# A change to a kernel

A Trainium2 kernel in raw Bass. Each change is traced through the code before it is run; then its result is given, and at the end why.

## The inputs

From the reference program:

~~~python
D_MODEL = 1024
BATCH = 1
SEQ = 512
DEPTH = 1
CTX_LEN = 256
GRID_W = 64
RET_HEADS = 8
RET_DK = 64
RET_DV = 64
QK_WIDTH = RET_HEADS * RET_DK
RET_WIDTH = RET_HEADS * RET_DV
RET_CHUNK = 128
ROPE_PAIRS_PER_AXIS = RET_DK // 4
ROPE_BASE = 10000.0
FNET_GROUPS = 4
FNET_GROUP_DIM = 128
FNET_WIDTH = FNET_GROUPS * FNET_GROUP_DIM
MIX_WIDTH = RET_WIDTH + FNET_WIDTH
Q_OFF = 0
K_OFF = Q_OFF + QK_WIDTH
V_OFF = K_OFF + QK_WIDTH
G_OFF = V_OFF + RET_WIDTH
F_OFF = G_OFF + RET_WIDTH
IN_WIDTH = F_OFF + FNET_WIDTH
PEER_HEADS = 8
PEER_D_KEY = 256
PEER_N_KEYS = 128
PEER_N_EXPERTS = PEER_N_KEYS * PEER_N_KEYS
PEER_TOPK = 16
PEER_BLOCK = 128
N_MOD = 6
EPS = 1e-6
kernel_name = 'hybrid_retention_fnet_peer_dit_layer'
_drawn_inputs = setup_inputs
def setup_inputs(seed: int = 0) -> dict:
    key = jax.random.key(seed)
    ks = jax.random.split(key, 24)
    f32 = jnp.float32
    def nrm(k, shape, scale):
        return jax.random.normal(k, shape, f32) * scale
    def gain(k, shape):
        return 1.0 + 0.05 * jax.random.normal(k, shape, f32)
    base_decay = -(5.0 + jnp.arange(RET_HEADS, dtype=f32)) * np.float32(np.log(2.0))
    return {
        'x': nrm(ks[0], (BATCH, SEQ, D_MODEL), 1.0),
        'c': nrm(ks[1], (BATCH, D_MODEL), 1.0),
        'ctx': nrm(ks[2], (BATCH, CTX_LEN, D_MODEL), 1.0),
        'c_ctx': nrm(ks[3], (D_MODEL,), 1.0),
        'w_ada': nrm(ks[4], (DEPTH, D_MODEL, N_MOD * D_MODEL), 0.5 * D_MODEL ** -0.5),
        'b_ada': nrm(ks[5], (DEPTH, N_MOD * D_MODEL), 0.01),
        'norm_pre_mix': gain(ks[6], (DEPTH, D_MODEL)),
        'norm_post_mix': gain(ks[7], (DEPTH, D_MODEL)),
        'w_in': nrm(ks[8], (DEPTH, D_MODEL, IN_WIDTH), D_MODEL ** -0.5),
        'ret_decay_fwd': base_decay[None, :] + nrm(ks[9], (DEPTH, RET_HEADS), 0.05),
        'ret_decay_bwd': base_decay[None, :] + nrm(ks[10], (DEPTH, RET_HEADS), 0.05),
        'ret_norm_gain': gain(ks[11], (DEPTH, RET_WIDTH)),
        'w_out': nrm(ks[12], (DEPTH, MIX_WIDTH, D_MODEL), MIX_WIDTH ** -0.5),
        'norm_pre_ffn': gain(ks[13], (DEPTH, D_MODEL)),
        'norm_post_ffn': gain(ks[14], (DEPTH, D_MODEL)),
        'peer_w_query': nrm(ks[15], (DEPTH, D_MODEL, PEER_HEADS * PEER_D_KEY), D_MODEL ** -0.5),
        'peer_sub_keys_1': nrm(ks[16], (DEPTH, PEER_N_KEYS, PEER_D_KEY // 2), (PEER_D_KEY // 2) ** -0.5),
        'peer_sub_keys_2': nrm(ks[17], (DEPTH, PEER_N_KEYS, PEER_D_KEY // 2), (PEER_D_KEY // 2) ** -0.5),
        'peer_u': nrm(ks[18], (DEPTH, PEER_N_EXPERTS, D_MODEL), D_MODEL ** -0.5),
        'peer_v': nrm(ks[19], (DEPTH, PEER_N_EXPERTS, D_MODEL), D_MODEL ** -0.5),
    }
def setup_inputs(seed=0):
    import zlib
    import numpy as np
    out = dict(_drawn_inputs(seed))
    spreads = {}
    factors = {'norm_post_ffn': 3.984}
    for name, (base, spread) in spreads.items():
        noise = np.random.default_rng([zlib.crc32(name.encode()), seed]).standard_normal(out[name].shape)
        drawn = base * np.exp(spread * noise) if base else spread * noise
        out[name] = jnp.asarray(drawn.astype(out[name].dtype))
    for name, factor in factors.items():
        out[name] = (out[name] * factor).astype(out[name].dtype)
    return out
~~~

## The kernel

This version passes the check below. Parts that the changes do not touch are left out, as marked.

~~~python
from contextlib import ExitStack
import math
import numpy as np
import concourse.bass as bass
from concourse import mybir
F32 = mybir.dt.float32
F32R = mybir.dt.float32r
U32 = mybir.dt.uint32
F16 = mybir.dt.float16
ALU = mybir.AluOpType
ACT = mybir.ActivationFunctionType
AX = mybir.AxisListType.X
P = 128
D = 1024
KC = D // P
N = 512
TB = N // P
# ... lines 18 to 21 left out
DH = 64
PAIRS = HEADS // 2
W512 = 512
GROUPS = 4
EPS = 1e-6
PH = 8
TOPK = 16
CAND = 64
PICKS = PH * TOPK
KEYS = 128
EB = 128
NEG = -3.0e38
RAW = 4
SPLIT = 4
PART_RING = 4
OUT_UNITS = ((0, 2), (0, 3), (1, 2), (1, 3), (0, 0), (0, 1), (1, 0), (1, 1))
Q_BANKS = (0, 1)
ND = 384
# ... lines 40 to 45 stand in the diff
EXP_AT = PART_A - 3
REST_DVE = PART_A + 2
PART_END = PART_A + STEPS // 7 * 8 + STEPS % 7
CHUNK = 64
CHUNK_STEPS = CHUNK // TOK_STEP
CHUNKS = ND // CHUNK
GRP = 8
GROUPS_V = EB // GRP
BUFS = 2
U_RING = 4
V_RING = 4
G_RING = 6
G_EARLY = 9
W_SCALE = 2.0 ** 14
# ... lines 60 to 67 left out
FIRST_W_AT = (EB - 9, EB - 7, EB - 4)
# ... lines 69 to 72 left out
def act_rows(b):
# ... lines 74 to 77 left out
    if b >= EB:
        return 1 if b < EB + V_ACT else 0
    late = PICKS - V_ACT - FIRST_ROWS - STEPS - 3 * (PART_END - PART_A - STEPS)
    return share(late, b - STORED_AT, EB - STORED_AT)
def mix_rows(b):
    return share(PICKS, b - MIX_V, EB - 4 - MIX_V) if MIX_V <= b < EB - 4 else 0
# ... lines 84 to 89 left out
def gathers_at():
    third = sum(SEARCH_ROWS[2])
    used = [19 + 5 * k // 4 for k in range(third)] + [34 + k for k in range(sum(SEARCH_ROWS[3]))]
    used += [PART_A - 2] * EARLY_ROWS + [b for b in range(PART_A, EB + V_ACT) for _ in range(act_rows(b))]
    first = []
    for k in range(PICKS):
        due = max(14 + k, used[k] - 5)
        behind = row_behind(k)
        first.append(due if behind is None else max(due, used[behind] + 2))
    return [[k for k in range(PICKS) if first[k] == b] for b in range(REST_DVE)]
C_C, C_BADA, C_NPM, C_NPF, C_POST, C_RET, C_DECP, C_DECH, C_END = 0, 16, 64, 72, 80, 96, 100, 108, 124
ROPE_KINDS = 6
def plan_units():
# ... lines 103 to 105 left out
    units += [("out", half * W512, j) for half, j in OUT_UNITS]
    units += [("q", c * P, 0) for c in range(2 * PH)]
    return units
def build(nc, x, ctxt, cols, w_ada, w_in, w_out, w_q, keys, u_t, u_nat, v_nat, rope, dft, dft_small, ident_in,
# ... lines 110 to 113 left out
    with es:
        def sem(name):
            return es.enter_context(nc.semaphore(name))
# ... lines 117 to 132 left out
        def small(name, shape, dt=F32):
            size = 4 * int(np.prod(shape))
            t = at(name, small_at[0], shape, dt)
            small_at[0] += -(-size // 64) * 64
            assert small_at[0] <= 229344
            return t
# ... lines 139 to 147 left out
        xs = at("xs", rC, [TB, D])
        dft_raw = at("dft_raw", rC, [2 * TB, N])
        x2 = at("x2", rC, [TB, D])
        ada_w = [at(f"ada_w{k}", rE + 8 * K * k if k < 4 else rF + 8 * K * (k - 4), [2 * D]) for k in range(KC)]
        mod_rows = at("mod_rows", rI, [2 * D])
        part_w = [at(f"part_w{i}", (rJ + 8 * K, rJ + 12 * K, rI + 8 * K, rI + 12 * K)[i], [D]) for i in range(PART_RING)]
        part_acc = [at(f"part_acc{g}", (rH if g < 2 else rF) + 4 * K * (g % 2), [D]) for g in range(4)]
        diag = at("diag", rG + 8 * K, [2, D])
# ... lines 156 to 158 left out
        gg_both = at("gg_both", rB + 8 * K, [2, D])
        gg_last = at("gg_last", rH + 4 * K, [D])
        raw = at("raw", rD, [RAW, D])
        blk_raw = [at(f"blk_raw{i}", (rD, rD + 4 * K, rC, rC + 4 * K)[i], [D]) for i in range(U_RING)]
        g_buf = at("g_buf", rD + 8 * K, [2, ND])
        row_at = (rH, rJ, rJ + 12 * K, rD + 12 * K, rC + 8 * K, rC + 12 * K, rJ + 8 * K, rE + 22 * K, rE + 26 * K)
        rows = [at(f"rows{i}", row_at[i], [D]) for i in range(G_EARLY)]
        ws_hi = [at(f"ws_hi{i}", rE + 8 * K * i, [D], F32R) for i in range(SPLIT)]
        ws_lo = [at(f"ws_lo{i}", rE + 8 * K * i + 4 * K, [D], F32R) for i in range(SPLIT)]
# ... lines 168 to 170 left out
        picks = at("picks", rE + 16 * K, [3, TB, PICKS])
# ... lines 172 to 174 left out
        cx = at("cx", rJ + 8 * K, [CB, D])
# ... lines 176 to 181 left out
        coef_hi = at("coef_hi", rE + 19 * K, [V_RING, ND], F32R)
        coef_lo = at("coef_lo", rE + 25 * K, [V_RING, ND], F32R)
        vs_hi = [at(f"vs_hi{i}", (rJ + 4 * K, rE, rE + 8 * K, rA + 16 * K)[i], [D], F32R) for i in range(V_RING)]
        vs_lo = [at(f"vs_lo{i}", (rJ + 4 * K, rE, rE + 8 * K, rA + 16 * K)[i] + 4 * K, [D], F32R) for i in range(V_RING)]
# ... lines 186 to 201 left out
        xn2 = at("xn2", rG, [TB, D])
        out_tmp = at("out_tmp", rF, [TB, D])
# ... lines 204 to 208 left out
        cpf = at("cpf", rB + 5 * K, [2, PICKS])
        cp_at = at("cp_at", rB + 6 * K, [5, PICKS], U32)
        w_stage = at("w_stage", rF, [2, EB, CHUNK])
        grp_g = at("grp_g", rF, [BUFS, GRP, ND])
        grp_w = at("grp_w", rF + 24 * K, [BUFS, CHUNKS, GRP, CHUNK])
        x2_back = at("x2_back", rI, [TB, D])
        fin = at("fin", rA, [TB, D])
        fin_sq = at("fin_sq", rD, [D])
        colp = small("colp", [C_END])
        ident = small("ident", [P])
        rope_sb = small("rope_sb", [TB, ROPE_KINDS, 32])
        csil = small("csil", [KC, 2])
        ones = small("ones", [P])
        mod2 = small("mod2", [4, KC])
        mod2_a = small("mod2_a", [KC])
        keys_sb = small("keys_sb", [2, KEYS])
        dfs_raw = small("dfs_raw", [2, P])
        dfs_hi = small("dfs_hi", [2, P], F32R)
        dfs_lo = small("dfs_lo", [2, P], F32R)
        mod_a = small("mod_a", [KC, 2])
        mod_b = small("mod_b", [KC, 2])
        mod_t = small("mod_t", [KC, 2])
        ss = small("ss", [8])
        rs = small("rs", [8])
        blocks = small("blocks", [P])
        lg = small("lg", [24])
        lgt = small("lgt", [6, 24])
        ck_pos = small("ck_pos", [2, CB])
        ck_dec = small("ck_dec", [2, CB, HEADS])
        delta = small("delta", [P])
        r_fwd = small("r_fwd", [P])
        r_bwd = small("r_bwd", [P])
        pos_rows = small("pos_rows", [2, P])
        chunk_dec = small("chunk_dec", [2, PAIRS])
        iota_b = small("iota_b", [P], F16)
# ... lines 244 to 247 left out
        cp = small("cp", [PICKS], U32)
        sm = small("sm", [TB * PH])
        ids = small("ids", [PICKS], U32)
        sp_w = small("sp_w", [PICKS])
        sp_act = small("sp_act", [PICKS])
        sp_coef = small("sp_coef", [PICKS])
        guard = small("guard", [1])
        junk = at("junk", rJ + 4 * K, [D])
        full2 = at("full2", rI, [2, N])
        junk2 = at("junk2", rB, [2, D])
        ps = es.enter_context(nc.psum_tensor("ps", [P, 8, 512], F32))
# ... lines 259 to 292 left out
        y_whole, ysq_done, yms_done, yrt_done, yrs_done, y_scaled = (
            sem("y_whole"), sem("ysq_done"), sem("yms_done"), sem("yrt_done"), sem("yrs_done"), sem("y_scaled"))
# ... lines 295 to 302 left out
        x2_out, x2_in, h2_done, ids_done = (
            sem("x2_out"), sem("x2_in"), sem("h2_done"), sem("ids_done"))
        rows_in = [sem(f"rows_in{i}") for i in range(G_EARLY)]
        rows_used, sp_w_done, sp_gelu, sp_coef_done = (
            sem("rows_used"), sem("sp_w_done"), sem("sp_gelu"), sem("sp_coef_done"))
        g_out = [sem("g_out0"), sem("g_out1")]
        cur_done, oh_done, w_mm, w_evac = sem("cur_done"), sem("oh_done"), sem("w_mm"), sem("w_evac")
        w_stored = [sem("w_stored0"), sem("w_stored1")]
        v_hi, v_lo, coef_done, coef_r, coef_l, v_mm = (
# ... lines 312 to 318 stand in the diff
            src = dram_k[kind].rearrange("(c p) n -> p c n", p=P)
            if kind == "q":
                return src[:, :, c0:c0 + P]
            return src[:, 2 * j:2 * j + 2, c0:c0 + W512]
        def unit_dst(n):
            t = raw[:, n % RAW, :]
            return t.rearrange("p (c n) -> p c n", c=KC if units[n][0] == "q" else 2)
        def slot(n):
            return n % 2 if 16 <= n < 20 else n % SPLIT
# ... lines 328 to 346 left out
        def _(sp):
            def load_unit(n):
                if n >= RAW:
                    sp.wait_ge(split_lo, n - RAW + 1)
                sp.dma_start(unit_dst(n), unit_src(n)).then_inc(raw_in[n % RAW], 16)
            def load_part(u):
                if u == 0:
                    sp.wait_ge(tr_done, 2 * KC)
                if u >= PART_RING:
                    sp.wait_ge(part_done, u - PART_RING + 1)
                g, kc = divmod(u, KC)
                sp.dma_start(part_w[u % PART_RING][:], w_ada[kc * P:(kc + 1) * P, (2 + g) * D:(3 + g) * D],
                             ).then_inc(part_in[u % PART_RING], 16)
            sp.dma_start(xs[:], x.rearrange("(b p) d -> p b d", p=P)).then_inc(x_in, 16)
            sp.dma_start(cx[:], ctxt.rearrange("(b p) d -> p b d", p=P)).then_inc(cx_in, 16)
            for kc in range(KC):
                sp.dma_start(ada_w[kc][:], w_ada[kc * P:(kc + 1) * P, 0:2 * D]).then_inc(ada_in[kc], 16)
            for n in range(n_units):
                if n == 8:
                    sp.dma_start(dft_raw[:], dft).then_inc(dft_in, 16)
                if n == 20 + RAW:
                    sp.wait_ge(dft_l, 4)
                    sp.dma_start(x2[:], x.rearrange("(b p) d -> p b d", p=P)).then_inc(x_again, 16)
# ... lines 370 to 373 left out
            sp.wait_ge(xn_done, 10)
            sp.dma_start(x2_dram.rearrange("(b p) d -> p b d", p=P), x2[:]).then_inc(x2_out, 16)
            def load_u(b):
                if b >= U_RING:
                    sp.wait_ge(u_lo, b - U_RING + 1)
                sp.dma_start(blk_raw[b % U_RING][:], u_t[b:b + 1, :, :].rearrange("a p n -> p (a n)"),
                             ).then_inc(blk_in[b % U_RING], 16)
            def store_w(chunk, piece):
                e = EB // CHUNK_STEPS
                dst = w_dram[chunk:chunk + 1, :, :].rearrange("a p n -> p (a n)")
                sp.dma_start(dst[:, piece * (e * CHUNK):(piece + 1) * (e * CHUNK)],
                             w_stage[:, chunk % 2, piece * e:(piece + 1) * e, :].rearrange("p b t -> p (b t)"),
                             ).then_inc(w_stored[chunk % 2], 16)
            def load_v(b):
                if b >= U_RING:
                    sp.wait_ge(v_lo, b - U_RING + 1)
                else:
                    sp.wait_ge(u_lo, EB - U_RING + b + 1)
                sp.dma_start(blk_raw[b % U_RING][:], v_nat[b * P:(b + 1) * P, :]).then_inc(blk_in[b % U_RING], 16)
            sp.wait_ge(split_lo, n_units - 3)
            load_u(0)
            sp.wait_ge(split_lo, n_units - 2)
            load_u(1)
            sp.wait_ge(x2_out, 16)
# ... lines 398 to 400 left out
            for b in range(EB):
                if b + U_RING < EB:
                    load_u(b + U_RING)
                else:
                    load_v(b + U_RING - EB)
                q = spreads_after(b)
                for _ in range(b >= PART_END or q is not None and q >= CHUNK_STEPS):
                    if stored < CHUNKS * CHUNK_STEPS:
                        if stored % CHUNK_STEPS == 0:
                            sp.wait_ge(w_evac, 2 * CHUNK_STEPS * (stored // CHUNK_STEPS + 1))
                        store_w(stored // CHUNK_STEPS, stored % CHUNK_STEPS)
                        stored += 1
            assert stored == CHUNKS * CHUNK_STEPS
            for half in range(2):
                sp.wait_ge(w_stored[half], 16 * CHUNK_STEPS * (CHUNKS // 2))
            for b in range(U_RING, EB):
                if b == 3 * U_RING:
# ... lines 418 to 426 stand in the diff
                      allow_small_or_imprecise_dtypes=True).then_inc(iotas, 1)
            pool.iota(iota_k[:], [[1, TOPK]], base=0, channel_multiplier=0,
                      allow_small_or_imprecise_dtypes=True).then_inc(iotas, 1)
            pool.iota(ck_pos[:, 0, :], [[-P, CB]], base=NCTX - 1, channel_multiplier=-1,
                      allow_small_or_imprecise_dtypes=True).then_inc(iotas, 1)
            pool.iota(ck_pos[:, 1, :], [[P, CB]], base=0, channel_multiplier=1,
                      allow_small_or_imprecise_dtypes=True).then_inc(iotas, 1)
            pool.iota(delta[:], [[1, P]], base=0, channel_multiplier=-1,
                      allow_small_or_imprecise_dtypes=True).then_inc(iotas, 1)
# ... lines 436 to 457 left out
            def gather(k):
                if row_behind(k) is not None:
                    pool.wait_ge(rows_used, row_behind(k) + 1)
                pool.indirect_dma_start(rows[row_slot(k)][:], None, u_nat if k < PICKS else v_nat,
                                        bass.IndirectOffsetOnAxis(ids[:, k % PICKS:k % PICKS + 1], 0),
                                        ).then_inc(rows_in[row_slot(k)], 16)
            begun = False
            placed = gathers_at()
            for b, due in enumerate(placed):
                rest(b)
                for k in due:
                    if not begun:
                        pool.wait_ge(ids_done, 1)
                        pool.wait_ge(x2_out, 16)
                        begun = True
# ... lines 473 to 483 stand in the diff
            act.dma_start(ident[:], ident_in).then_inc(ident_ld, 16)
            act.dma_start(rope_sb[:], rope).then_inc(rope_in, 16)
            act.dma_start(dfs_raw[:], dft_small).then_inc(tail_in, 16)
            act.dma_start(keys_sb[:], keys).then_inc(tail_in, 16)
            act.wait_ge(cols_in, 16)
            act.activation(csil[:].rearrange("p c t -> p (c t)"), colp[:, C_C:C_BADA], ACT.Silu).then_inc(silu_done, 1)
            act.activation(lgt[:, 0, :], colp[:, C_DECP:C_END], ACT.Exp).then_inc(lg_act, 1)
            act.wait_ge(lg_step, 1)
            act.activation(lgt[:, 2, :], lgt[:, 1, :], ACT.Ln).then_inc(lg_act, 1)
            def squares(srcs, to, first):
                for m, (src, bank) in enumerate(srcs):
                    if first + m:
                        act.wait_ge(sq_done, first + m)
                    act.activation(junk[:] if to is None else to, src, ACT.Square,
                                   accum_out=ss[:, bank:bank + 1]).then_inc(sq_done, 1)
# ... lines 499 to 503 left out
            act.activation(rs[:, 0:6], ss[:, 0:6], ACT.Sqrt).then_inc(rt_done, 1)
            act.wait_ge(ckd_done, 4)
            act.activation(ck_dec[:], ck_dec[:], ACT.Exp).then_inc(ret_act, 1)
            act.activation(chunk_dec[:].rearrange("p d c -> p (d c)"), lg[:, 0:2 * PAIRS], ACT.Exp,
                           scale=float(P)).then_inc(ret_act, 1)
# ... lines 509 to 517 left out
            act.activation(mod_rows[0:2, 0:D], ps[0:2, 0:2, :].rearrange("p a n -> p (a n)"),
# ... lines 519 to 531 left out
            def take_piece(p):
# ... lines 533 to 538 left out
                for cb in range(CB if p < 2 else 0):
                    src = ps[:, c_banks[p][cb], :]
                    act.activation([ck_sb, cv_sb][p][:, cb, :], src, ACT.Copy,
                                   scale=[DH ** -0.5, 1.0][p]).then_inc(proj_taken, 1)
# ... lines 543 to 589 left out
            def square(c2):
# ... lines 591 to 593 left out
                act.activation(ret_sq[:, c2 % 2, :], ps[:, 2 * c2 + 1, :], ACT.Square).then_inc(rsq_done, 1)
            act.wait_ge(dft1_done, 8)
            act.wait_ge(iotas, 7)
            for c2 in range(PAIRS):
                for d in range(2):
                    act.activation(dec_rows[:, c2, d, :], pos_rows[:, d, :], ACT.Exp,
                                   scale=lg[:, d * PAIRS + c2:d * PAIRS + c2 + 1]).then_inc(dec_done, 1)
            def root_ret(c2):
                act.wait_ge(rms_done, c2 + 1)
                act.activation(ret_rs[:, c2, :], ret_rs[:, c2, :], ACT.Sqrt).then_inc(rrt_done, 1)
# ... lines 604 to 630 left out
            act.activation(gg_last[:], gg_both[:, 1, :], ACT.Copy).then_inc(gg_step, 1)
            def square_y(tb):
                act.wait_ge(y_whole, tb + 1)
                if tb:
                    act.wait_ge(ysq_done, tb)
                act.activation(junk2[:, 0, :], y_banks[:, tb, :], ACT.Square,
                               accum_out=ss[:, tb:tb + 1]).then_inc(ysq_done, 1)
            def root_y(tb):
                act.wait_ge(yms_done, tb + 1)
                act.activation(rs[:, tb:tb + 1], ss[:, tb:tb + 1], ACT.Sqrt).then_inc(yrt_done, 1)
            def square_x(tb):
# ... lines 642 to 644 left out
                act.activation(junk2[:, 1, :], x2[:, tb, :], ACT.Square, accum_out=ss[:, 4 + tb:5 + tb]).then_inc(xsq_done, 1)
            def root_x(tb):
                act.wait_ge(xms_done, tb + 1)
                act.activation(rs[:, 4 + tb:5 + tb], ss[:, 4 + tb:5 + tb], ACT.Sqrt).then_inc(xrt_done, 1)
# ... lines 649 to 680 left out
            def load_first_g(piece):
                k = slice(piece * GRP // 2, (piece + 1) * GRP // 2)
                act.dma_start(grp_g[:, 0, k, :].rearrange("p k n -> p (k n)"),
                              g_dram[:, k.start * ND:k.stop * ND]).then_inc(grp_in[0], 16)
            def load_first_w(piece):
                a = slice(2 * piece, 2 * piece + 2)
# ... lines 687 to 695 left out
            def take_w(q):
# ... lines 697 to 700 left out
                for r in range(2):
                    t0 = TOK_STEP * k + 4 * r
                    src = ps[:, 2 + r, :].rearrange("p (t b) -> p b t", t=4)
                    act.activation(w_stage[:, chunk % 2, :, t0:t0 + 4], src, ACT.Copy,
                                   scale=1.0 / W_SCALE).then_inc(w_evac, 1)
            def round_v(b):
                act.wait_ge(blk_in[b % U_RING], 16 * ((EB + b) // U_RING + 1))
                if b == 0:
                    act.wait_ge(oh_done, STEPS)
                elif b == 1:
                    act.wait_ge(act_done, EB - 1)
                elif b < V_RING:
                    act.wait_ge(act_done, EB)
                else:
                    act.wait_ge(v_mm, b - V_RING + 1)
                act.activation(vs_hi[b % V_RING][:], blk_raw[b % U_RING][:], ACT.Copy).then_inc(v_hi, 1)
                act.wait_ge(coef_done, b + 1)
                act.activation(coef_hi[:, b % V_RING, :], coef[:, b % 2, :], ACT.Copy).then_inc(coef_r, 1)
# ... lines 719 to 722 left out
            for b in range(EB):
                if b + 2 < EB:
# ... lines 725 to 737 left out
                if b == EB - 2:
                    round_v(0)
            for b in range(EB):
                if b:
                    round_v(b)
                if b == MIX_V - 1:
                    act.wait_ge(rows_used, PICKS)
                    act.activation(sp_act[:], sp_act[:], ACT.Gelu).then_inc(sp_gelu, 1)
                if b % GRP == 0 and b // GRP + BUFS - 1 < GROUPS_V:
                    if b // GRP + BUFS - 1 == GROUPS_V - 1:
                        for half in range(2):
                            act.wait_ge(g_out[half], 16 * (EB // 2))
                    load_group(b // GRP + BUFS - 1)
            def root(i, tb):
                act.wait_ge(yms_done, TB + i + 1)
                act.activation(rs[:, tb:tb + 1], ss[:, tb:tb + 1], ACT.Sqrt).then_inc(yrt_done, 1)
            act.wait_ge(v_lo, EB)
            for i, tb in enumerate(FIN_ORDER):
                if tb < TD:
                    act.wait_ge(v_whole, tb + 1)
                else:
                    act.wait_ge(rows_used, 2 * PICKS)
                if i:
                    act.wait_ge(ysq_done, TB + i)
                act.activation(fin_sq[:], ps[:, 2 * tb:2 * tb + 2, :].rearrange("p a n -> p (a n)"), ACT.Square,
                               accum_out=ss[:, tb:tb + 1]).then_inc(ysq_done, 1)
                root(i, tb)
        @block.vector
        def _(dve):
            dve.wait_ge(silu_done, 1)
            steps = [0]
            def lgs(ins):
                steps[0] += 1
                ins.then_inc(lg_step, 1)
                dve.wait_ge(lg_step, steps[0])
            dve.wait_ge(lg_act, 1)
            lgs(dve.tensor_scalar(lgt[:, 1, :], lgt[:, 0, :], -1.0, 1.0, ALU.mult, ALU.add))
            lgs(dve.tensor_scalar(lgt[:, 3, :], lgt[:, 1, :], -1.0, 1.0, ALU.mult, ALU.add))
            lgs(dve.tensor_scalar(lgt[:, 4, :], lgt[:, 3, :], 0.0, None, ALU.is_equal))
            lgs(dve.tensor_tensor(lgt[:, 3, :], lgt[:, 3, :], lgt[:, 4, :], ALU.add))
# ... lines 778 to 793 left out
            for h in range(HEADS):
                dve.wait_ge(exp_step, h + 1)
                dve.scalar_tensor_tensor(mask[:, h, :], r_fwd[:], lg[:, 8 + h:9 + h], mask[:, h, :], ALU.mult,
                                         ALU.add).then_inc(expo_done, 1)
            dve.wait_ge(sq_done, 6)
            dve.tensor_scalar(ss[:, 0:6], ss[:, 0:6], 1.0 / D, EPS, ALU.mult, ALU.add).then_inc(ms_done, 1)
            dve.wait_ge(rt_done, 1)
            dve.reciprocal(rs[:, 0:6], rs[:, 0:6]).then_inc(rs_done, 1)
            dve.wait_ge(rs_done, 1)
            for tb in range(TB):
                dve.tensor_scalar(xs[:, tb, :], xs[:, tb, :], rs[:, tb:tb + 1], None, ALU.mult).then_inc(xn_done, 1)
            for tb in range(CB):
                dve.tensor_scalar(cx[:, tb, :], cx[:, tb, :], rs[:, TB + tb:TB + tb + 1], None, ALU.mult).then_inc(xn_done, 1)
            msteps = [0]
            def modulation(bank, bada, gain):
                sh = ps[:, bank, 0:2 * KC].rearrange("p (c t) -> p c t", t=2)
                sc = ps[:, bank, 2 * KC:4 * KC].rearrange("p (c t) -> p c t", t=2)
                dve.tensor_tensor(mod_b[:], sh, colp[:, bada:bada + KC].unsqueeze(2).broadcast_to([P, KC, 2]),
                                  ALU.add).then_inc(mod_step, 1)
                dve.tensor_tensor(mod_t[:], sc, colp[:, bada + KC:bada + 2 * KC].unsqueeze(2).broadcast_to([P, KC, 2]),
                                  ALU.add).then_inc(mod_step, 1)
                msteps[0] += 2
                dve.wait_ge(mod_step, msteps[0])
                dve.scalar_tensor_tensor(mod_a[:], mod_t[:], 1.0,
                                         colp[:, gain:gain + KC].unsqueeze(2).broadcast_to([P, KC, 2]),
                                         ALU.add, ALU.mult).then_inc(mod_step, 1)
# ... lines 820 to 825 left out
            dve.tensor_copy(mod_rows[0:2, D:2 * D], ps[0:2, 2:4, :].rearrange("p a n -> p (a n)")).then_inc(rows_out, 1)
# ... lines 827 to 835 left out
            def modulated(kc):
                for m, t in ((2 * kc, xT), (2 * kc + 1, cxT)):
# ... lines 838 to 840 left out
                    dve.tensor_scalar(t[:, kc, :], t[:, kc, :], mod_a[:, kc, m % 2:m % 2 + 1],
                                      mod_b[:, kc, m % 2:m % 2 + 1], ALU.mult, ALU.add).then_inc(full_done, 1)
# ... lines 843 to 845 left out
            def add_parts(i):
                for u in part_group(i):
# ... lines 848 to 852 left out
                    else:
                        dve.wait_ge(part_done, u)
                        dve.scalar_tensor_tensor(part_acc[g][:], part_w[u % PART_RING][:], csil[:, kc, 0:1],
                                                 part_acc[g][:], ALU.mult, ALU.add).then_inc(part_done, 1)
# ... lines 857 to 866 left out
            def rope(t, kind, tbs):
                for tb in tbs:
# ... lines 869 to 882 left out
                    dve.tensor_tensor(t[:, tb, :], rope_tmp[:, s, 0, :], rope_tmp[:, s, 1, :], ALU.add).then_inc(rope_step, 1)
# ... lines 884 to 898 left out
            def scan(d):
# ... lines 900 to 902 left out
                for n in range(TB):
# ... lines 904 to 910 left out
                    for a in range(2):
                        own = blocks_of(ps[:, n, :], a)
                        if n:
                            ins = dve.tensor_tensor(blocks_of(new, a), blocks_of(new, a), own, ALU.add)
# ... lines 915 to 918 left out
            for p in range(n_proj + 1):
                for j in range(4 if 0 < p < n_proj else 0):
# ... lines 921 to 930 left out
                    if p == 4 and j == 0:
                        dve.wait_ge(mod2_sum, 1)
                        dve.tensor_tensor(mod2[:].rearrange("p g c -> p (g c)"), ps[:, 4, 0:4 * KC],
                                          colp[:, C_BADA + 2 * KC:C_BADA + 6 * KC], ALU.add).then_inc(mod2_step, 1)
                        dve.wait_ge(mod2_step, 1)
                        dve.scalar_tensor_tensor(mod2_a[:], mod2[:, 2, :], 1.0, colp[:, C_NPF:C_NPF + KC], ALU.add,
# ... lines 937 to 992 left out
            def mean_square(c2):
                dve.wait_ge(rsum_done, c2 + 1)
                dve.tensor_scalar(ret_rs[:, c2, :], ps[:, 6, :], 1.0 / DH, EPS, ALU.mult, ALU.add).then_inc(rms_done, 1)
# ... lines 996 to 1050 left out
            def mean_y(tb):
                dve.wait_ge(ysq_done, tb + 1)
                dve.tensor_scalar(ss[:, tb:tb + 1], ss[:, tb:tb + 1], 1.0 / D, EPS, ALU.mult, ALU.add).then_inc(yms_done, 1)
            def mean_x(tb):
                dve.wait_ge(xsq_done, tb + 1)
                dve.tensor_scalar(ss[:, 4 + tb:5 + tb], ss[:, 4 + tb:5 + tb], 1.0 / D, EPS, ALU.mult,
                                  ALU.add).then_inc(xms_done, 1)
                dve.wait_ge(xrt_done, tb + 1)
                dve.reciprocal(rs[:, 4 + tb:5 + tb], rs[:, 4 + tb:5 + tb]).then_inc(xrs_done, 1)
            dve.wait_ge(x_again, 16)
            dve.wait_ge(gg_step, 4)
            for tb in range(TB):
                mean_y(tb)
                dve.wait_ge(yrt_done, tb + 1)
                dve.reciprocal(rs[:, tb:tb + 1], rs[:, tb:tb + 1]).then_inc(yrs_done, 1)
                dve.wait_ge(yrs_done, tb + 1)
                dve.scalar_tensor_tensor(out_tmp[:, tb, :], y_banks[:, tb, :], rs[:, tb:tb + 1], gg_both[:, 0, :], ALU.mult,
                                         ALU.mult).then_inc(y_scaled, 1)
                dve.wait_ge(y_scaled, tb + 1)
                dve.tensor_tensor(x2[:, tb, :], x2[:, tb, :], out_tmp[:, tb, :], ALU.add).then_inc(x2_done, 1)
# ... lines 1071 to 1074 left out
                dve.tensor_scalar(xn2[:, tb, :], x2[:, tb, :], rs[:, 4 + tb:5 + tb], None, ALU.mult).then_inc(xn_done, 1)
            for m in range(KC + 1):
                if m < KC:
# ... lines 1078 to 1081 left out
                    dve.tensor_scalar(full2[:, m % 2, :], ps[:, 2 + m % 4, :], mod2_a[:, m:m + 1], mod2[:, 1, m:m + 1],
                                      ALU.mult, ALU.add).then_inc(full_done, 1)
# ... lines 1084 to 1126 left out
            def act_row(k):
                dve.wait_ge(rows_in[row_slot(k)], 16 * (row_turn(k) + 1))
                dve.tensor_tensor_reduce(rows[row_slot(k)][:], rows[row_slot(k)][:], wide, 1.0, 0.0, ALU.mult, ALU.add,
                                         sp_act[:, k:k + 1]).then_inc(rows_used, 1)
            def search(tb, k, between):
                if tb not in TOP_ORDER[0:2]:
                    best_keys((tb,), (k,), [(h, a) for h in range(PH) for a in range(2)], between)
                first, second = tv[k][:, 0, :, :], tv[k][:, 1, :, :]
                for i0, i1, at0, width in ((0, 1, 0, 16), (1, 4, 16, 8), (4, 8, 40, 4), (8, 16, 56, 1)):
                    shape = [P, PH, i1 - i0, width]
                    dst = cand[:, :, at0:at0 + (i1 - i0) * width].rearrange("p h (i j) -> p h i j", j=width)
                    step(dve.tensor_tensor(dst, first[:, :, i0:i1].unsqueeze(3).broadcast_to(shape),
                                           second[:, :, 0:width].unsqueeze(2).broadcast_to(shape), ALU.add), i0 == 8)
                top16([cand[:, h, :] for h in range(PH)], [first[:, h, :] for h in range(PH)],
                      [cp[:, h * TOPK:(h + 1) * TOPK] for h in range(PH)], PH, between)
                step(dve.tensor_scalar(cp_at[:, 0, :], cp[:], 56, 2, ALU.is_ge, ALU.mult))
                step(dve.scalar_tensor_tensor(cp_at[:, 1, :], cp[:], 40, cp_at[:, 0, :], ALU.is_ge, ALU.add))
                step(dve.scalar_tensor_tensor(cp_at[:, 2, :], cp[:], 16, cp_at[:, 1, :], ALU.is_ge, ALU.add))
                step(dve.tensor_tensor(cp_at[:, 3, :], low_bits[:].broadcast_to([P, PICKS]), cp_at[:, 2, :],
# ... lines 1146 to 1153 left out
                step(dve.tensor_copy(sm[:, 0:PH], first[:, :, 0]))
                for half in range(2):
                    step(dve.tensor_tensor(eq.rearrange("p h k a -> p (h k) a"),
                                           cpf[:, half, :].unsqueeze(2).broadcast_to([P, PICKS, TOPK]),
                                           (iota_k if half else row_start)[:].unsqueeze(1).broadcast_to([P, PICKS, TOPK]),
                                           ALU.is_equal if half else ALU.is_ge))
                    step(dve.tensor_tensor(eq, eq, tif[:, half, :, :].unsqueeze(2).broadcast_to([P, PH, TOPK, TOPK]),
                                           ALU.mult))
                    step(dve.tensor_reduce(picks[:, half, tb, :], eq.rearrange("p h k a -> p (h k) a"), AX, ALU.add))
                    between()
                step(dve.tensor_tensor(picks[:, 2, tb, :].rearrange("p (h k) -> p h k", h=PH), first,
# ... lines 1165 to 1173 left out
            for i, tb in enumerate(TOP_ORDER):
                search(tb, i % 2, rows_between(SEARCH_ROWS[i]))
                if tb == TD:
                    dve.scalar_tensor_tensor(ids[:], picks[:, 0, tb, :], 128.0, picks[:, 1, tb, :], ALU.mult,
                                             ALU.add).then_inc(ids_done, 1)
# ... lines 1179 to 1181 left out
            dve.tensor_reduce(sm[:], picks[:, 2, :, :].rearrange("p b (h k) -> p (b h) k", h=PH), AX,
                              ALU.add).then_inc(soft_step, 1)
# ... lines 1184 to 1189 left out
            dve.tensor_copy(sp_w[:], picks[:, 2, TD, :]).then_inc(sp_w_done, 1)
# ... lines 1191 to 1220 left out
            def mix_row(k):
                g = PICKS + k
                dve.wait_ge(rows_in[row_slot(g)], 16 * (row_turn(g) + 1))
                if k == 0:
                    dve.wait_ge(rows_used, PICKS)
                    ins = dve.tensor_scalar(wide, rows[row_slot(g)][:], sp_coef[:, 0:1], None, ALU.mult)
                else:
                    dve.wait_ge(rows_used, g)
                    ins = dve.scalar_tensor_tensor(wide, rows[row_slot(g)][:], sp_coef[:, k:k + 1], wide, ALU.mult, ALU.add)
                ins.then_inc(rows_used, 1)
# ... lines 1231 to 1239 left out
            for b in range(PART_A, EB):
# ... lines 1241 to 1247 left out
            def coefficients(b):
# ... lines 1249 to 1251 left out
                if b >= 2:
                    dve.wait_ge(coef_l, b - 1)
# ... lines 1254 to 1256 left out
            def rests(b):
                p = b % V_RING
                dve.wait_ge(v_hi, b + 1)
                dve.tensor_tensor(vs_lo[p][:], blk_raw[b % U_RING][:], vs_hi[p][:].bitcast(F32),
                                  ALU.subtract).then_inc(v_lo, 1)
                dve.wait_ge(coef_r, b + 1)
                dve.tensor_tensor(coef_lo[:, p, :], coef[:, b % 2, :], coef_hi[:, p, :].bitcast(F32),
                                  ALU.subtract).then_inc(coef_l, 1)
            for b in range(EB):
                coefficients(b)
                rests(b)
                some_rows(act_rows(EB + b))
                if b == MIX_V:
                    dve.wait_ge(sp_gelu, 1)
                    dve.tensor_tensor(sp_coef[:], sp_act[:], sp_w[:], ALU.mult).then_inc(sp_coef_done, 1)
                    dve.wait_ge(sp_coef_done, 1)
                mix_some(mix_rows(b))
            assert rows_done[0] == PICKS
# ... lines 1275 to 1290 stand in the diff
                pe.matmul(o, lh, rh, start=start, stop=False, skip_group_check=True)
                pe.matmul(o, lh, rl, start=False, stop=False, skip_group_check=True)
                return pe.matmul(o, ll, rh, start=False, stop=stop, skip_group_check=True)
            def ada_chunk(kc):
                pe.wait_ge(ada_in[kc], 16)
                for n in range(4):
                    last = pe.matmul(ps[0:2, n, :], csil[:, kc, :], ada_w[kc][:, n * 512:(n + 1) * 512],
                                     start=kc == 0, stop=kc == KC - 1)
                last.then_inc(ada_used, 1)
            def transposed(kc):
# ... lines 1301 to 1340 left out
            def sum_parts(first, last):
                if first == 0:
# ... lines 1343 to 1346 left out
                for u in range(first, last):
# ... lines 1348 to 1352 left out
            def states(d):
# ... lines 1354 to 1359 left out
                for c2 in range(PAIRS):
                    col = slice(c2 * P, (c2 + 1) * P)
                    for jb in range(CB):
                        pe.matmul(ps[:, 0, col], ck_w[d][:, jb, col], cv_sb[:, jb, col], start=jb == 0,
                                  stop=jb == CB - 1)
                for n in range(TB - 1):
                    for c2 in range(PAIRS):
                        col = slice(c2 * P, (c2 + 1) * P)
                        last = pe.matmul(ps[:, 1 + n, col], k_w[d][:, n, col],
                                         v_sb[:, n if d == 0 else TB - 1 - n, col], start=True, stop=True)
                last.then_inc(st_done, 1)
            for p in range(n_proj):
                for j in range(4):
# ... lines 1373 to 1381 left out
                    for r, (th, tl, tb, bank) in enumerate(rows_of):
# ... lines 1383 to 1389 left out
                        for kk in range(2):
                            kc = 2 * j + kk
                            if p == 4:
                                col = slice(tb * P, (tb + 1) * P)
                                last = split_mm(ps[:, bank, :], hi[:, kk, col], lo[:, kk, col], th[:, kc, :],
                                                tl[:, kc, :], kc == 0, kc == KC - 1)
                                continue
                            last = split_mm(ps[:, bank, :], th[:, kc, tb * P:(tb + 1) * P], tl[:, kc, tb * P:(tb + 1) * P],
# ... lines 1398 to 1406 left out
            def dft1(g):
                for t in range(2):
# ... lines 1409 to 1415 left out
                    for tb in range(TB):
                        last = split_mm(ps[:, bank, :], f_hi[:, tb, g * P:(g + 1) * P], f_lo[:, tb, g * P:(g + 1) * P],
                                        dft_hi[:, TB * t + tb, :], dft_lo[:, TB * t + tb, :], tb == 0, tb == TB - 1)
                    last.then_inc(dft1_done, 1)
            def dft2(g):
                pe.wait_ge(y_l, 2 * g + 2)
                for t in range(2):
                    last = split_mm(ps[:, 2 * g, :], dfs_hi[:, t, :], dfs_lo[:, t, :], y_hi[:, g % 2, t, :],
# ... lines 1424 to 1434 left out
            def score(h):
                r = slice(64 * (h % 2), 64 * (h % 2) + 64)
# ... lines 1437 to 1440 left out
                for c in range(TB):
                    tok = slice(c * P, (c + 1) * P)
                    last = pe.matmul(ps[:, 2 * (h % 3), tok], kT[r, h // 2, tok], qT[r, h // 2, tok], start=True,
                                     stop=True)
                last.then_inc(sc_done, 1)
            def outputs(c2):
# ... lines 1447 to 1449 left out
                for d in range(2):
                    for c in range(TB):
                        tok = slice(c * P, (c + 1) * P)
                        pe.matmul(bank[:, tok], state[d][:, c if d == 0 else TB - 1 - c, c2, :],
                                  q_dec[:, c2 % 2, d, tok], start=d == 0 and c == 0, stop=False,
                                  skip_group_check=True)
                pe.wait_ge(msc_done, 2 * c2 + 2)
                for h in (2 * c2, 2 * c2 + 1):
                    a = h % 2
                    for c in range(TB):
                        tok = slice(c * P, (c + 1) * P)
                        last = pe.matmul(ps[64 * a:64 * a + 64, 2 * c2 + 1, tok], v_sb[:, c, h * DH:(h + 1) * DH],
                                         scores[:, h, tok], start=False, stop=True, skip_group_check=True)
# ... lines 1463 to 1491 left out
            def out_part(s, tb, start, stop):
                half, j = OUT_UNITS[s - 20]
                hi, lo = unit_k(s)
                mh, ml = (ret_hi, ret_lo) if j < 2 else (four_hi, four_lo)
                for kk in range(2):
                    kc = (2 * j + kk) % 4
                    last = split_mm(ps[:, 2 * tb + half, :], mh[:, kc, tb * P:(tb + 1) * P], ml[:, kc, tb * P:(tb + 1) * P],
# ... lines 1499 to 1548 left out
            def query_part(m, kc):
# ... lines 1550 to 1552 left out
                last = split_mm(ps[:, Q_BANKS[m % 2], :], hi[:, kc, :], lo[:, kc, :], hT_hi[:, kc, :],
# ... lines 1554 to 1569 left out
            def products(b, p, free):
# ... lines 1571 to 1575 left out
                for kc in range(KC):
                    last = split_mm(ps[:, p, 0:ND], hi[:, kc, :], lo[:, kc, :], hT_hi[:, kc, 0:ND], hT_lo[:, kc, 0:ND],
# ... lines 1578 to 1595 left out
            for r in range(3):
                for tb in range(TD):
# ... lines 1598 to 1600 left out
            def part(j, blk, q, free):
# ... lines 1602 to 1606 left out
            def q0(j):
                return j // 8 * 7 + j % 8
            for j in range(16):
                part(j, PART_A + j, q0(j), 2 * q0(j) if q0(j) else None)
            with pe.Fori(1, STEPS // 14) as i:
                for j in range(16):
                    part(j, 16 * i + (PART_A + j), 14 * i + q0(j), 28 * i + 2 * q0(j))
            for j in range(STEPS // 14 * 16, PART_END - PART_A):
                part(j, PART_A + j, q0(j), 2 * q0(j))
# ... lines 1616 to 1635 stand in the diff
                mix_experts(p, p, first=p == 0)
# ... lines 1637 to 1644 stand in the diff
    col_ids = np.tile(np.arange(GRID_W, dtype=np.float32), rows)
    pairs = DH // 4
    freqs = (np.float32(10000.0) ** (-np.arange(pairs, dtype=np.float32) / np.float32(pairs))).astype(np.float32)
    ang = np.concatenate([row_ids[:, None] * freqs, col_ids[:, None] * freqs], axis=-1).astype(np.float32)
    cos, sin = np.cos(ang).astype(np.float32), np.sin(ang).astype(np.float32)
    s = np.float32(DH ** -0.5)
    kinds = np.stack([cos, -sin, sin, cos * s, -sin * s, sin * s], axis=1)
    rope = np.ascontiguousarray(kinds.reshape(TB, P, ROPE_KINDS, 32).transpose(1, 0, 2, 3))
    t = np.arange(N)
# ... lines 1654 to 1657 left out
    small = np.stack([np.cos(a), -np.sin(a)], axis=1) / 256.0
    f = np.float32
    return rope, np.ascontiguousarray(big.astype(f)), np.ascontiguousarray(small.astype(f)), np.eye(P, dtype=f)
def layout(x, c, ctx, c_ctx, w_ada, b_ada, norm_pre_mix, norm_post_mix, w_in, ret_decay_fwd, ret_decay_bwd,
           ret_norm_gain, w_out, norm_pre_ffn, norm_post_ffn, peer_w_query, peer_sub_keys_1, peer_sub_keys_2,
           peer_u, peer_v):
    def col(a, n):
        return np.asarray(a).reshape(n, P).T
    cc = np.stack([col(c[0], KC), col(c_ctx, KC)], axis=2).reshape(P, 2 * KC)
# ... lines 1667 to 1669 left out
    cols = np.concatenate([cc, col(b_ada[0], 6 * KC), col(norm_pre_mix[0], KC), col(norm_pre_ffn[0], KC),
                           col(norm_post_mix[0], KC), col(norm_post_ffn[0], KC), col(ret_norm_gain[0], PAIRS), dec_pairs,
                           dec_heads], axis=1)
    keys = np.stack([np.asarray(peer_sub_keys_1)[0].T, np.asarray(peer_sub_keys_2)[0].T], axis=1)
    u_t = np.asarray(peer_u)[0].reshape(EB, P, KC, P).transpose(0, 3, 2, 1).reshape(EB, P, D)
# ... lines 1675 to 1679 left out
def kernel(**inputs):
# ... lines 1681 to 1685 left out
    out = nc.dram_tensor("out", [N, D], F32, kind="ExternalOutput").ap()
    g_dram = nc.dram_tensor("g_dram", [P, EB * ND + 1024], F32).ap()
    w_dram = nc.dram_tensor("w_dram", [CHUNKS, P, EB * CHUNK], F32).ap()
    x2_dram = nc.dram_tensor("x2_dram", [N, D], F32).ap()
    build(nc, **args, out=out, g_dram=g_dram, w_dram=w_dram, x2_dram=x2_dram)
    r = run_bass_kernel_spmd(nc, [arrays], core_ids=[0])
    return r.results[0]["out"].reshape(1, N, D)
~~~

## The check

Each version is built for the chip and then run in the instruction-level simulator with its race detector on. The run must end, and the outputs must be finite and agree with the reference within bounds. A version can fail by a data race, a semaphore race, a deadlock, NaN or inf, wrong values, a read of memory that it has not written, or a refusal by the build. The simulator fills memory that was never written with NaN and refuses most reads of bytes that still belong to an earlier tile.

## Change 1, to the kernel above

~~~diff
--- before.py
+++ after.py
@@ -40,6 +40,7 @@
 TD = ND // P
 TOP_ORDER = (3, 0, 1, 2)
 FIN_ORDER = (3, 0, 1, 2)
+FIN_PARTS = 2
 TOK_STEP = 8
 STEPS = ND // TOK_STEP
 PART_A = 54
@@ -312,7 +313,7 @@
             sem("v_hi"), sem("v_lo"), sem("coef_done"), sem("coef_r"), sem("coef_l"), sem("v_mm"))
         grp_in = [sem(f"grp_in{i}") for i in range(BUFS)]
         v_whole, out_done = sem("v_whole"), sem("out_done")
-        fin_done = [sem("fin_dve"), sem("fin_pool")]
+        fin_done = sem("fin_done")
         dram_k = {"in": w_in, "out": w_out, "q": w_q}
         def unit_src(n):
             kind, c0, j = units[n]
@@ -418,9 +419,11 @@
                     sp.dma_start(x2_back[:], x2_dram.rearrange("(b p) d -> p b d", p=P)).then_inc(x2_in, 16)
                 load_v(b)
             for i, tb in enumerate(FIN_ORDER):
-                sp.wait_ge(fin_done[1 - i % 2], i // 2 + 1)
-                sp.dma_start(out.rearrange("(b p) d -> p b d", p=P)[:, tb, :], fin[:, tb, :]).then_inc(out_done, 16)
-            sp.wait_ge(out_done, 16 * TB)
+                for h in range(FIN_PARTS):
+                    part = slice(h * D // FIN_PARTS, (h + 1) * D // FIN_PARTS)
+                    sp.wait_ge(fin_done, FIN_PARTS * i + h + 1)
+                    sp.dma_start(out.rearrange("(b p) d -> p b d", p=P)[:, tb, part], fin[:, tb, part]).then_inc(out_done, 16)
+            sp.wait_ge(out_done, 16 * TB * FIN_PARTS)
         @block.gpsimd
         def _(pool):
             pool.iota(iota_b[:], [[1, P]], base=0, channel_multiplier=0,
@@ -473,11 +476,6 @@
                     gather(k)
             for k in range(sum(len(due) for due in placed), 2 * PICKS):
                 gather(k)
-            for i in (0, 2):
-                tb = FIN_ORDER[i]
-                pool.wait_ge(x2_in, 16)
-                pool.wait_ge(y_scaled, TB + i + 1)
-                pool.tensor_tensor(fin[:, tb, :], fin[:, tb, :], x2_back[:, tb, :], ALU.add).then_inc(fin_done[1], 1)
         @block.scalar
         def _(act):
             act.dma_start(colp[:], cols).then_inc(cols_in, 16)
@@ -1275,16 +1273,22 @@
             assert mixed[0] == PICKS
             dve.wait_ge(x2_in, 16)
             for i, tb in enumerate(FIN_ORDER):
+                if tb < TD:
+                    dve.wait_ge(v_whole, tb + 1)
+                else:
+                    dve.wait_ge(rows_used, 2 * PICKS)
+                dve.tensor_tensor(fin[:, tb, :], ps[:, 2 * tb:2 * tb + 2, :].rearrange("p a n -> p (a n)"), gg_last[:],
+                                  ALU.mult).then_inc(y_scaled, 1)
                 dve.wait_ge(ysq_done, TB + i + 1)
                 dve.tensor_scalar(ss[:, tb:tb + 1], ss[:, tb:tb + 1], 1.0 / D, EPS, ALU.mult, ALU.add).then_inc(yms_done, 1)
                 dve.wait_ge(yrt_done, TB + i + 1)
                 dve.reciprocal(rs[:, tb:tb + 1], rs[:, tb:tb + 1]).then_inc(yrs_done, 1)
                 dve.wait_ge(yrs_done, TB + i + 1)
-                dve.scalar_tensor_tensor(fin[:, tb, :], ps[:, 2 * tb:2 * tb + 2, :].rearrange("p a n -> p (a n)"),
-                                         rs[:, tb:tb + 1], gg_last[:], ALU.mult, ALU.mult).then_inc(y_scaled, 1)
-                if i % 2:
-                    dve.wait_ge(y_scaled, TB + i + 1)
-                    dve.tensor_tensor(fin[:, tb, :], fin[:, tb, :], x2_back[:, tb, :], ALU.add).then_inc(fin_done[0], 1)
+                dve.wait_ge(y_scaled, TB + i + 1)
+                for h in range(FIN_PARTS):
+                    part = slice(h * D // FIN_PARTS, (h + 1) * D // FIN_PARTS)
+                    dve.scalar_tensor_tensor(fin[:, tb, part], fin[:, tb, part], rs[:, tb:tb + 1], x2_back[:, tb, part],
+                                             ALU.mult, ALU.add).then_inc(fin_done, 1)
         @block.tensor
         def _(pe):
             def split_mm(o, lh, ll, rh, rl, start, stop):
@@ -1616,20 +1620,20 @@
             with pe.Fori(PART_END // 2, EB // 2) as i:
                 for p in range(2):
                     products(2 * i + p, p, 2 * i + (p - 1))
-            def mix_experts(b, p, first=False, final=False):
+            def mix_block(p, tb, start, stop):
+                for half in range(2):
+                    tok = slice(tb * P, (tb + 1) * P)
+                    col = slice(half * 512, half * 512 + 512)
+                    last = split_mm(ps[:, 2 * tb + half, :], coef_hi[:, p, tok], coef_lo[:, p, tok],
+                                    vs_hi[p][:, col], vs_lo[p][:, col], start, stop)
+                return last
+            def mix_experts(b, p, first=False):
                 pe.wait_ge(coef_l, b + 1)
                 for tb in (1, 2, 0) if first else range(TD):
                     if first and tb == 0:
                         pe.wait_ge(gelu_done, EB)
-                    for half in range(2):
-                        tok = slice(tb * P, (tb + 1) * P)
-                        col = slice(half * 512, half * 512 + 512)
-                        last = split_mm(ps[:, 2 * tb + half, :], coef_hi[:, p, tok], coef_lo[:, p, tok],
-                                        vs_hi[p][:, col], vs_lo[p][:, col], first, final)
-                    if final:
-                        last.then_inc(v_whole, 1)
-                if not final:
-                    last.then_inc(v_mm, 1)
+                    last = mix_block(p, tb, first, False)
+                last.then_inc(v_mm, 1)
             pe.wait_ge(w_evac, 2 * STEPS)
             pe.wait_ge(oh_done, STEPS)
             for p in range(V_RING):
@@ -1637,8 +1641,12 @@
             with pe.Fori(1, EB // V_RING - 1) as i:
                 for p in range(V_RING):
                     mix_experts(V_RING * i + p, p)
-            for p in range(V_RING):
-                mix_experts(EB - V_RING + p, p, final=p == V_RING - 1)
+            for tb in range(TD):
+                for p in range(V_RING):
+                    if tb == 0:
+                        pe.wait_ge(coef_l, EB - V_RING + p + 1)
+                    last = mix_block(p, tb, False, p == V_RING - 1)
+                last.then_inc(v_whole, 1)
 def tables():
     rows = N // GRID_W
     row_ids = np.repeat(np.arange(rows, dtype=np.float32), GRID_W)
~~~

### Trace

1. Hunks in the diff's order.
   - `FIN_PARTS = 2` is added.
   - `fin_done` changes from two semaphores to one.
   - SP's final stores become two 512-column halves per block, waiting on `fin_done` and ending at `16 * TB * FIN_PARTS`.
   - Pool loses its two final adds of `x2_back` into `fin`, with its waits on `x2_in` and `y_scaled`.
   - DVE's final loop now multiplies PSUM banks 2tb, 2tb+1 by `gg_last` into `fin` before the statistics. It then does `fin * rs + x2_back` in two halves.
   - PE gains `mix_block`; `mix_experts` loses `final`; the last four expert blocks run tb-outer and p-inner, with `v_whole` raised per tb.

2. `fin_done` and the SP waits. DVE is the only incrementer. Trip i=0 (tb=3) gives 1, 2; i=1 (tb=0) gives 3, 4; i=3 (tb=2) gives 7, 8. SP waits for `2*i + h + 1`: 1, 2, then 3, 4, up to 8. The same slice formula, 0:512 and 512:1024, is used by writer and reader. Each increment rides on the producing instruction, so each store follows its own half. `out_done` gets 8 DMAs x 16 = 128, and the wait is 16*4*2 = 128. Only the complete total is waited for, so partial completions from different DMAs cannot satisfy it early.

3. Removed Pool block. Does any use of `fin_done[0]` or `[1]` remain in printed lines? The SP use is rewritten and the DVE use is replaced. DVE keeps `dve.wait_ge(x2_in, 16)` ahead of the loop, which covers its reads of `x2_back`. Nothing printed needs the Pool's adds any longer.

4. `v_mm` count. Previously the last round raised it for three of its four blocks; now it raises none. The first round gives 4, and Fori 1..30 gives 31-1 = 30 trips x 4 = 120, a total of 124. The printed waiter is `act.wait_ge(v_mm, b - V_RING + 1)`, whose maximum at b=127 is 124. It is met exactly. The lines left out of `coefficients` may contain other waits; the printed part shows `coef_l, b - 1`.

5. Last PE round. Does moving all p under tb=0 create a cycle? At tb=0 the waits are `coef_l` >= 125, 126, 127, 128. `coef_l` 128 comes from `rests(127)`, which needs `v_hi` 128 and `coef_r` 128. ACT's `round_v(127)` needs `v_mm` 124, raised before this round begins, and `coef_done` 128 from DVE itself. No printed dependency returns to the new PE round. For tb=1 and 2 all four values have already been waited for in PE order, so those operands are ready. Ring slots 0..3 hold blocks 124..127, and nothing overwrites them afterwards because `round_v` ends at b=127.

6. Accumulation. In the last round start is False everywhere, and stop is True at p==3. Each tb receives four blocks, as before, only in another order. Banks are 0,1 then 2,3 then 4,5. `v_whole` is 1, 2, 3 after tb 0, 1, 2, each on the last matmul. Matmuls complete in program order, so a reader of banks 0,1 after `v_whole` >= 1 sees finished sums while PE writes banks 2,3. There is no PE conflict there.

7. DVE arithmetic and legality. The new `tensor_tensor` has one PSUM input and one SBUF input (`gg_last`) with an SBUF output, which VectorE allows. Flattened, the two banks are 1024 columns, matching D. The result is y*gg, then times rs, plus x2; algebraically this equals the old formula. `dve.wait_ge(y_scaled, TB + i + 1)` gives 5, 6, 7, 8 after four earlier increments, so it orders the product's write before `fin` is read. The wait on `yrs_done` orders `rs`.

8. Earlier write of `fin[:, 3, :]`. The old write followed ACT's square. Now it follows only DVE's own loop and `rows_used` 256. `fin` spans rA to rA+16K, while `vs_hi[3]` begins at rA+16K, so the live V slot is outside. DVE has already waited for `coef_r` 128 in `rests(127)`, so ACT's rounding reads are over. The old path waited for nothing later from PE either: ACT's wait was `v_lo` EB. SBUF ordering closes on those lines.

9. PSUM access by two engines. For tb=0 DVE does `dve.wait_ge(v_whole, tb + 1)` and then reads `ps[:, 0:2, :]`. ACT does `act.wait_ge(v_whole, tb + 1)`, then `act.activation(fin_sq[:], ps[:, 2 * tb:2 * tb + 2, :]...)` on banks 0,1. What orders the pair? ACT additionally waits for `ysq_done` TB+1, which ACT itself raised at i=0. DVE waits for ACT's square only after the new read: `dve.wait_ge(ysq_done, TB + i + 1)` stands below the multiply. ACT does not wait for `y_scaled`. Neither direction has an edge.

10. The same test on the other trips. At i=0 (tb=3), DVE passes `rows_used` 256 and starts on banks 6,7. ACT passes `v_lo` 128 and `rows_used` 256 and squares banks 6,7; both wait for `rows_used` 256. At i=3 (tb=2), both are released by `v_whole` 3 on banks 4,5. Across trips, DVE at i cannot run ahead of ACT's square i-1, because it waited for `ysq_done`; the unordered pair is always the same tb.

11. Is a read beside a read harmful? The Trainium skill's PSUM page says any two different engines on one bank and quadrant collide, ScalarE read with VectorE read included. The hardware raises `PSUM_COLLISION` without stalling, and colliding readers mostly get wrong data. The access covers all 128 partitions, so every quadrant is shared. Before the change DVE read the banks only after `ysq_done`, `yms_done` and `yrt_done`, so this pair was ordered; the diff removes that edge. Whether the race detector counts two reads as a conflict is not shown by the printed code.

12. Weighing. Counts, slots, sums and the final values hold. The one fault found is the unordered pair of ACT Square and DVE multiply on banks 2tb, 2tb+1, first at tb=3, where both wait for the same semaphore value. If the detector follows the bank rule, it reports a PSUM bank conflict there. If it treats read pairs as harmless, the version would finish with right values. The forecast is a bank conflict, held with moderate confidence.

Verdict before the run: it fails with a data race (chance of passing: 44 in 100).

### Result

The version failed with a data race.

~~~text
PsumBankConflict: PSUM bank conflict (core 0): Activation READ(ps) and the earlier DVE READ(ps) both use PSUM bank 6, partitions 0-31, and nothing orders them: the earlier instruction is DVE instruction #2036 and engine Activation is only synchronized with DVE instructions through #2034.
Prior Instruction I-7830 : DVE TensorTensor wait:S[rows_used]>=256 out=[dt.float32@fin_165_set+3072:[[4096, 128], [1, 1024]]] in=[dt.float32@ps_set+3072:[[4096, 128], [1, 1024]], dt.float32@gg_last_86_set:[[1024, 128], [1, 1024]]] op=AluOpType.mult  update:S[y_scaled]++1
Current Instruction I-4411 : ACT Activation wait:S[rows_used]>=256 out=[dt.float32@fin_sq_166_set:[[1024, 128], [1, 1024]], dt.float32@ss_181_set+3:[[8, 128], [1, 1]]] in=[dt.float32@ps_set+3072:[[4096, 128], [1, 1024]], 0, 1, 0] func=ActivationFunctionType.Square  update:S[ysq_done]++1
~~~

## Trying a fix

Steps 9 to 11 found this fault. Activation I-4411 is ACT's Square and I-7830 is DVE's `gg_last` multiply, #2036, at tb=3 on bank 6. Both wait for `rows_used` 256; ACT knows DVE only through #2034. The multiply must follow the same block's `ysq_done`.

~~~diff
--- before.py
+++ after.py
@@ -1278,8 +1278,8 @@
                 else:
                     dve.wait_ge(rows_used, 2 * PICKS)
+                dve.wait_ge(ysq_done, TB + i + 1)
+                dve.tensor_scalar(ss[:, tb:tb + 1], ss[:, tb:tb + 1], 1.0 / D, EPS, ALU.mult, ALU.add).then_inc(yms_done, 1)
                 dve.tensor_tensor(fin[:, tb, :], ps[:, 2 * tb:2 * tb + 2, :].rearrange("p a n -> p (a n)"), gg_last[:],
                                   ALU.mult).then_inc(y_scaled, 1)
-                dve.wait_ge(ysq_done, TB + i + 1)
-                dve.tensor_scalar(ss[:, tb:tb + 1], ss[:, tb:tb + 1], 1.0 / D, EPS, ALU.mult, ALU.add).then_inc(yms_done, 1)
                 dve.wait_ge(yrt_done, TB + i + 1)
                 dve.reciprocal(rs[:, tb:tb + 1], rs[:, tb:tb + 1]).then_inc(yrs_done, 1)
~~~

The `ysq_done` wait now precedes the multiply on every trip, so all four pairs are ordered. ACT's Square waits for nothing from the same trip of DVE, so no cycle arises; its root needs only `yms_done`, raised before the multiply, and touches no PSUM. All counts stay as they were. The remaining risk is a fault in the halved stores or final sums that the first stop hid, and it looks small. Chance of passing: 93 in 100.

The patched version passed the check.

The run confirms that Square before the multiply orders all four blocks, and that the halved stores and the tb-outer sums pass with it; it was not run on a chip. The patch cures the fault. It gives up only the overlap of the multiply with Square on the same block; the multiply may still overlap ACT's Sqrt. The waits on `v_whole` and `rows_used` kept above it are now implied by `ysq_done`, and harmless.

## Why change 1 failed

The deciding rule is the bank rule of the checker and of the Trainium skill's PSUM page: two different engines must be kept apart by bank and quadrant, two reads included. In the first kernel DVE's PSUM read came after `ysq_done`, `yms_done` and `yrt_done`, so it followed Square.

On a chip the same pair can also go wrong if the two reads overlap: that page measured `PSUM_COLLISION` and wrong data for ScalarE read against VectorE read. This kernel on a chip is not run.

The trace in hindsight. Steps 9 and 10 decided it, and step 11 supplied the bank rule. The recount agrees: `v_mm` reaches 4 + 30 x 4 = 124, `fin_done` 8 and `out_done` 128. Step 11's open doubt, whether the checker counts a read against a read, is settled: it does. Steps 4 and 5 rested partly on left-out lines of `coefficients`. The failing run got past them: the DVE read it names stands after `rests(127)`, which needs `v_hi` 128 and so `v_mm` 124. That run stopped before it could show `v_whole`, `fin_done` or the stores complete; the patched version ran through them and passed. The trace named no second fault, and none showed.

To carry over. When a PSUM read by one engine is moved ahead of a wait on another engine's read of the same bank, look for a remaining edge between the two. Two reads by ScalarE and VectorE of one bank and quadrant need ordering, even though neither changes the data.
